# A change to a kernel

A Trainium2 kernel in raw Bass. Each change is traced through the code before it is run; then its result is given, and at the end why.

## The inputs

From the reference program:

~~~python
D_MODEL = 1024
BATCH = 1
SEQ = 256
DEPTH = 1
CHUNK = 64
RWKV_HEAD_DIM = 64
RWKV_WIDTH = D_MODEL
RWKV_HEADS = RWKV_WIDTH // RWKV_HEAD_DIM
CONV_WIDTH = D_MODEL
CONV_KERNEL = 31
DECAY_LORA = D_MODEL // 16
A_LORA = D_MODEL // 16
V_LORA = D_MODEL // 32
G_LORA = D_MODEL // 8
D_FF = -(-8 * D_MODEL // (3 * 256)) * 256
N_IN_COLS = 3 * RWKV_WIDTH + 2 * CONV_WIDTH + 2 * D_MODEL
RMS_EPS = 1e-6
LN_EPS = 1e-5
GN_EPS = 64e-5
DEPTH_2 = 2
N_MIXERS = 2
N_SSD = (DEPTH_2 + 1) // 2
N_FOX = DEPTH_2 // 2
EPS = 1e-6
SSD_EXPAND = 2
SSD_D_INNER = SSD_EXPAND * D_MODEL
SSD_HEAD_DIM = 64
SSD_HEADS = SSD_D_INNER // SSD_HEAD_DIM
SSD_GROUPS = 4
SSD_HPG = SSD_HEADS // SSD_GROUPS
SSD_STATE = 128
SSD_CONV = 4
SSD_CHUNK = 128
SSD_CONV_DIM = SSD_D_INNER + 2 * SSD_GROUPS * SSD_STATE
SSD_IN_DIM = SSD_D_INNER + SSD_CONV_DIM + SSD_HEADS
FOX_HEAD_DIM = 64
FOX_HEADS = D_MODEL // FOX_HEAD_DIM
FOX_D = FOX_HEADS * FOX_HEAD_DIM
FOX_IN_DIM = 4 * FOX_D + FOX_HEADS
def setup_inputs(seed=0):
    out = dict(first_inputs(seed))
    for name, value in second_inputs(seed + 1).items():
        if name != "x":
            out[name + "_2"] = value
    return out
def setup_inputs(seed=0):
    import zlib
    import numpy as np
    out = dict(_drawn_inputs(seed))
    spreads = {}
    factors = {'decay_w1': 4.08,
     'decay_w2': 4.126,
     'k_k': 2.744,
     'gn_b': 8.0,
     'conv_b': 4.208,
     'conv_ln_b': 8.0,
     'mix_norm_g_2': 6.533,
     'ffn_norm_g_2': 8.0,
     'ssd_conv_b_2': 7.052,
     'ssd_d_2': 145.309,
     'ssd_norm_g_2': 8.0,
     'fox_b_f_2': 12.407,
     'fox_q_norm_g_2': 88.845,
     'fox_k_norm_g_2': 34.262,
     'ffn_conv_b_2': 8.0,
     'final_norm_g_2': 22.673}
    for name, (base, spread) in spreads.items():
        noise = np.random.default_rng([zlib.crc32(name.encode()), seed]).standard_normal(out[name].shape)
        drawn = base * np.exp(spread * noise) if base else spread * noise
        out[name] = __import__('jax').numpy.asarray(drawn.astype(out[name].dtype))
    for name, factor in factors.items():
        out[name] = (out[name] * factor).astype(out[name].dtype)
    return out
~~~

## The kernel

This version passes the check below. Parts that the changes do not touch are left out, as marked.

~~~python
from contextlib import ExitStack
import concourse.bass as bass
from concourse import mybir
F32 = mybir.dt.float32
F32R = mybir.dt.float32r
ALU = mybir.AluOpType
ACT = mybir.ActivationFunctionType
AX_X = mybir.AxisListType.X
P = 128
T = 256
D = 1024
KC = D // P
FF = 2816
FC = FF // P
UNIT_COLS = 512
M_PER_UNIT = UNIT_COLS // P
LOOKAHEAD = 3
EXP_MINUS_HALF = 0.6065306597126334
RMS_EPS, LN_EPS, GN_EPS = 1e-6, 1e-5, 64e-5
# ... lines 20 to 26 stand in the diff
GLU_TAPS = 3
MASKED = -1e30
class Layer:
# ... lines 30 to 36 left out
def params_of(a):
    out = []
    for name in ("pre_mix_norm", "post_mix_norm", "pre_ffn_norm", "post_ffn_norm", "mu_rkv", "mu_wag", "decay_w0",
                 "a_0", "k_k", "k_a", "r_k", "gn_w", "gn_b", "conv_dw", "conv_b", "conv_ln_w", "conv_ln_b",
                 "mix_norm_g_2", "ffn_norm_g_2", "ssd_conv_w_2", "ssd_conv_b_2", "ssd_norm_g_2",
                 "ffn_conv_w_2", "ffn_conv_b_2", "final_norm_g_2"):
        ap = a[name]
# ... lines 44 to 50 stand in the diff
    with ctx:
        sems = {}
        def sem(name):
            if name not in sems:
                sems[name] = ctx.enter_context(nc.semaphore(name))
            return sems[name]
        def sb(name, shape, dt=F32):
            return ctx.enter_context(nc.sbuf_tensor(name, shape, dt))
        raw = [sb(f"raw{i}", [P, KC, UNIT_COLS]) for i in range(2)]
        w_hi = [sb(f"w_hi{i}", [P, KC, P], F32R) for i in range(M_PER_UNIT)]
        w_lo = [sb(f"w_lo{i}", [P, KC, P], F32R) for i in range(M_PER_UNIT)]
        x_res = sb("x_res", [P, KC, T])
        x_hi_base = nc.sbuf_base
        x_hi = sb("x_hi", [P, KC, T], F32R)
        x_lo = sb("x_lo", [P, KC, T], F32R)
# ... lines 66 to 69 left out
        ident = sb("ident", [P, P])
        ones = sb("ones", [P, P])
        blk = sb("blk", [P, P])
        tri = sb("tri", [P, P])
        scan_mask = sb("scan_mask", [P, T])
# ... lines 75 to 80 stand in the diff
        bonus = small[0:RWKV_HEADS, :]
        chunk_decay = sb("chunk_decay", [P, KC, NCHUNK])
        heads_col = sb("heads_col", [SSD_HEADS, 4])
        fox_g = sb("fox_g", [P, 4])
# ... lines 85 to 88 left out
        col, n_rows = {}, 0
# ... lines 90 to 93 left out
        par = sb("par", [P, n_rows])
        def slot(i):
            return pj[:, 8 * i:8 * i + 8, :]
        R, K, V, U, GATE, BK, KK, A, TMP, W, G = 0, 1, 2, 3, 4, 5, 7, 8, 9, 10, 11
        ZR, ZC, OUT1 = K, A, R
        SQ = GATE
        mix_tmp, rate_tmp = slot(BK), slot(BK + 1)
# ... lines 101 to 111 stand in the diff
        tmp2 = sub[:, 0:8, :]
        w2 = pj[:, 8 * V:8 * V + 12, :].rearrange("p a b -> p (a b)")
        LORA = 8
# ... lines 115 to 119 left out
        quarter = [slice(CHUNK * r, CHUNK * r + CHUNK) for r in range(4)]
# ... lines 121 to 128 left out
        BLOCK = CHUNK // 2
# ... lines 130 to 135 left out
        SLAB = 4
# ... lines 137 to 174 left out
        NS, FOX_UNITS, O_GROUP = 4, 16, 4
# ... lines 176 to 179 left out
        def fox_unit(i):
            q, r = divmod(i, O_GROUP)
            first = 2 * O_GROUP * (q // 2) + 4 * (r // 2) + r % 2
# ... lines 183 to 186 left out
        pb = [ctx.enter_context(nc.psum_tensor(f"pb{i}", [P, 512], F32)) for i in range(8)]
# ... lines 188 to 192 left out
        acs_dram = nc.dram_tensor("acs_dram", [3, SSD_HEADS, P], F32, kind="Internal").ap()
        sub_in = nc.dram_tensor("sub_in", [CHUNK, P, CHUNK], F32, kind="Internal").ap()
        cum_dram = nc.dram_tensor("cum_dram", [FOX_HEADS, T], F32, kind="Internal").ap()
# ... lines 196 to 243 left out
        landed = [[0, 0], [0, 0]]
        unit, item, evac = 0, 0, 0
        occupant = [[None, None], [None, None]]
        for ly in order:
            ly.u0, ly.item0, ly.evac0 = unit, item, evac
            ly.landed, ly.free = ([], []), ([], [])
            for u in range(len(ly)):
                s = unit % 2
                for half in range(2):
                    landed[s][half] += 16 * ly.dmas[half]
                    ly.landed[half].append(landed[s][half])
                    ly.free[half].append(occupant[s][half])
                    occupant[s][half] = ("w_lo_ready", item + M_PER_UNIT // 2 * (half + 1))
                unit += 1
                item += M_PER_UNIT
                if u % ly.k_split == ly.k_split - 1:
                    evac += M_PER_UNIT
            ly.item1, ly.evac1 = item, evac
        def units(eng, ly, body, lead=0):
# ... lines 263 to 278 left out
        BONUS_MADE, PAIRS_MADE, R_DECAYED, GLU_MADE, INVERSES_MADE = 1, 2, 3, 4, 5
        STATE_ZEROED, GN_SQUARED, GN_ROOTED = 1, 2, 3
        def pe_layer(pe, ly, hi, lo, in_ready, in_base, hook=None, after_two=None, halfway=None, high_first=False):
            def body(u, p, last):
                part = u % ly.k_split if isinstance(u, int) else 0
                k0, nk = (ly.first_k(u), ly.nkc[u]) if isinstance(u, int) else (0, KC)
                first, final = part == 0, part == ly.k_split - 1
                group = u // ly.k_split if isinstance(u, int) else u
                done = 0
                if halfway and isinstance(u, int) and u == 0:
# ... lines 289 to 291 left out
                    for k in range(nk):
# ... lines 293 to 295 left out
                        for m in range(done):
                            if k == 0:
                                pe.wait_ge(sem("w_lo_ready"), ly.item0 + m + 1)
# ... lines 299 to 301 left out
                            mm = pe.matmul(o, w_lo[m][:, k, :], hi[:, k, :], start=False, stop=k == nk - 1)
                            if k == nk - 1:
                                mm.then_inc(sem("block_done"), 1)
                if high_first and isinstance(u, int) and u == 0:
                    done = LOOKAHEAD
                    for m in range(done):
                        pe.wait_ge(sem("evac_done"), ly.evac0 + m + 1)
                        pe.wait_ge(sem("w_lo_ready"), ly.item0 + m + 1)
                    for k in range(nk):
                        pe.wait_ge(sem("x_hi_ready"), in_base + k + 1)
# ... lines 312 to 314 left out
                    for m in range(done):
                        for k in range(nk):
                            if m == 0:
                                pe.wait_ge(sem(in_ready), in_base + k + 1)
                            mm = pe.matmul(pb[m][:, 0:T], w_hi[m][:, k, :], lo[:, k, :], start=False, stop=k == nk - 1)
                        mm.then_inc(sem("block_done"), 1)
                    after_two()
                for m in range(done, M_PER_UNIT):
                    pe.wait_ge(sem("w_lo_ready"), ly.item0 + M_PER_UNIT * u + m + 1)
                    if first:
                        pe.wait_ge(sem("evac_done"), ly.evac0 + M_PER_UNIT * group + m + 1)
                    for k in range(nk):
# ... lines 327 to 331 left out
                        mm = pe.matmul(o, w_lo[m][:, k, :], hi[:, k0 + k, :], start=False, stop=final and k == nk - 1)
                    mm.then_inc(sem("block_done"), 1)
                    if after_two and not done and isinstance(u, int) and (u, m) == (0, 1):
                        after_two()
# ... lines 336 to 341 stand in the diff
            if m % (M_PER_UNIT // 2) == 0:
                half = m // (M_PER_UNIT // 2)
                act.wait_ge(sem(f"landed{s}{half}"), nth(ly, u, p, ly.landed[half]))
# ... lines 345 to 356 stand in the diff
                split(eng, ly, 0, 0, m)
        def split_next(split, eng, ly, nxt, u, p, m, last):
            if m + LOOKAHEAD < M_PER_UNIT:
                split(eng, ly, u, p, m + LOOKAHEAD)
# ... lines 361 to 364 left out
        def act_layer(act, ly, hook=None, lead=0, nxt=None, begin=None):
# ... lines 366 to 373 left out
        def dve_layer(dve, ly, out_block, hook=None, rest_last=False, nxt=None, begin=None, lead=0):
# ... lines 375 to 382 left out
                        dve.wait_ge(sem("block_done"), ly.item0 + M_PER_UNIT * u + m + 1 + BANKS)
# ... lines 384 to 389 left out
        def par_col(name, i):
            c = col[name]
            return par[:, c + i:c + i + 1] if isinstance(i, int) else par[:, bass.ds(c + i, 1)]
        def tile(base, i):
            return pj[:, base + i, :]
        class Chain:
            def __init__(self, eng, name):
                self.eng, self.sem, self.n = eng, sem(name), 0
            def go(self, ins):
                ins.then_inc(self.sem, 1)
                self.n += 1
            def sync(self):
                self.eng.wait_ge(self.sem, self.n)
            def link(self, ins):
                self.go(ins)
                self.sync()
        X_BASE = {0: 0, 1: 4 * KC, 2: 5 * KC, 3: 6 * KC, 4: 7 * KC, "fox": 8 * KC, 5: 9 * KC}
        RSTD_NORM, RSTD_BRANCH = (1, 3, 5, 6, 7, 8, 9), (2, 4)
        def param_pieces(tiles):
            for name, rows, src in par_rows:
                r0 = 0
                while r0 < rows:
# ... lines 412 to 422 stand in the diff
        NORMS = [("pre_mix_norm", 0), ("pre_ffn_norm", 0), ("mix_norm_g_2", 0), ("ffn_norm_g_2", 0),
                 ("mix_norm_g_2", KC), ("ffn_norm_g_2", KC)]
        block = ctx.enter_context(nc.Block())
        @block.sync
        def _(sp):
            sp.dma_start(x_tok, a["x"][0].rearrange("(c p) d -> p c d", p=P)).then_inc(sem("x_loaded"), 16)
            load_params(sp, range(1), "par_first", slice(0, PAR_SHARE))
            for ly in order:
                s0 = ly.u0 % 2
                def body(u, p, last):
                    s = (ly.u0 + p) % 2
                    nk = ly.nkc[u] if isinstance(u, int) else KC
                    for half in range(2):
# ... lines 436 to 438 left out
                        if not isinstance(u, int):
                            sp.wait_ge(sem("w_lo_ready"), ly.item0 + M_PER_UNIT * (u - 2) + M_PER_UNIT // 2 * (half + 1))
                        elif ly.free[half][u]:
                            sp.wait_ge(sem(ly.free[half][u][0]), ly.free[half][u][1])
                        for c, src in parts:
                            sp.dma_start(raw[s][:, 0:nk, c], src).then_inc(sem(f"landed{s}{half}"), 16)
                if ly.name == "down0":
                    sp.wait_ge(sem("w_lo_ready"), L["up0"].item1)
                    sp.dma_start(dt_w, a["ssd_w_in_2"][0].rearrange("(k p) n -> p k n", p=P)[:, :, 5120:5120 + SSD_HEADS]).then_inc(sem("dt_w_loaded"), 16)
                if ly.name == "down1":
                    sp.wait_ge(sem("w_lo_ready"), L["up1"].item1)
# ... lines 450 to 458 left out
                if ly is order[0]:
# ... lines 460 to 463 left out
                    for i, (n, rows) in enumerate((("decay_w2", slice(0, 64)), ("a_2", slice(64, 128)), ("g_2", slice(0, 128)))):
                        sp.dma_start(w2[rows, D * i:D * i + D], a[n][0]).then_inc(sem("small_loaded"), 16)
# ... lines 466 to 472 left out
        def _(pool):
            ch = Chain(pool, "pool_chain")
            go, sync, link = ch.go, ch.sync, ch.link
# ... lines 476 to 478 left out
            pool.nop().then_inc(sem("const_ready"), 1)
# ... lines 480 to 493 left out
                                      pattern=[[-2, KC], [1, RWKV_HEADS]], channel_multiplier=0))
            link(pool.memset(scan_mask[:, :].rearrange("p (c s) -> p c s", s=CHUNK)[:, :, 0:1], 0.0))
# ... lines 496 to 501 stand in the diff
            pool.nop().then_inc(sem("const_ready"), 1)
            def add_squares(n):
                def add(i, j):
                    link(pool.tensor_tensor(sub[:, i:i + 2, :], sub[:, i:i + 2, :], sub[:, j:j + 2, :], ALU.add))
                for i in (0, 4):
                    pool.wait_ge(sem("sq_ready"), KC * n + i + 4)
                    add(i, i + 2)
# ... lines 509 to 520 stand in the diff
            pool.wait_ge(sem("gn_centred"), 4)
            pool.tensor_tensor(tmp2, slot(R), slot(R), ALU.mult).then_inc(sem("pool_stages"), 1)
            pool.wait_ge(sem("gn_root"), 4 + 1)
            pool.tensor_tensor(slot(R), slot(R), slot(TMP), ALU.mult).then_inc(sem("pool_stages"), 1)
# ... lines 525 to 534 left out
            def decay_piece(i):
                c, hq = divmod(i, 8)
                src = acs_dram[c].rearrange("(a h) l -> a (h l)", a=1)[:, 4 * P * hq:4 * P * hq + 4 * P]
                if i >= 2:
                    pool.wait_ge(sem(f"decay_landed{i % 2}"), 16 * (i // 2))
                pool.dma_start(att[i % NATT].rearrange("p h l -> p (h l)"), src.broadcast_to([P, 4 * P])).then_inc(sem(f"decay_landed{i % 2}"), 16)
# ... lines 541 to 548 left out
            for h in range(2):
                src = acs_dram[2].rearrange("(a m t) l -> t a m l", a=1, t=2)[h]
# ... lines 551 to 560 left out
            flat = cum_dram.rearrange("(a h) k -> a (h k)", a=1)
# ... lines 562 to 570 left out
        def _(act):
            ch = Chain(act, "act_chain")
            go, sync, link = ch.go, ch.sync, ch.link
# ... lines 574 to 582 left out
                    act.activation(x_hi[:, k, :], x_res[:, k, :], ACT.Copy, scale=par_col(name, o + k)).then_inc(sem("x_hi_ready"), 1)
# ... lines 584 to 600 left out
            def mix_keep(i, tiles):
                for k in tiles:
                    first = L["rk"].evac0 + KC * i if i < 2 else L["v"].evac0
                    act.wait_ge(sem("evac_done"), first + k + 1 + BANKS)
                    act.activation(slot((R, K, V)[i])[:, k, :], unmixed[i][:, k, :], ACT.Copy,
                                   scale=keep[:, KC * i + k:KC * i + k + 1]).then_inc(sem("mix_kept"), 1)
# ... lines 607 to 626 left out
            def lora_evac(f, dst, bias):
                for j in range(4):
# ... lines 629 to 631 left out
                    if bias:
                        go(act.activation(slot(dst)[:, 2 * j, :], bank[:, 0:T], ACT.Sigmoid, bias=par_col(bias, 2 * j)))
                        act.activation(slot(dst)[:, 2 * j + 1, :], bank[:, T:2 * T], ACT.Sigmoid,
                                       bias=par_col(bias, 2 * j + 1)).then_inc(sem("lora_ready"), 1)
# ... lines 636 to 640 left out
            def v_stages(u, m):
# ... lines 642 to 652 left out
                if i == 3:
                    sync()
                    act.wait_ge(sem("lora_ready"), 8)
                    for k in range(KC):
                        act.activation(rate_tmp[:, k, :], slot(A)[:, k, :], ACT.Identity, scale=par_col("k_a", k),
                                       bias=keep[:, 3 * KC + k:3 * KC + k + 1]).then_inc(sem("mix_kept"), 1)
                if i == 4:
# ... lines 660 to 662 left out
                    act.activation(slot(SQ), slot(SQ), ACT.Exp, scale=-0.5).then_inc(sem("kk_root"), 1)
                if i == 5:
                    act.wait_ge(sem("cum_ready"), KC)
                    act.activation(slot(W), slot(TMP), ACT.Exp, scale=-EXP_MINUS_HALF).then_inc(sem("decay_ready"), 1)
                    act.wait_ge(sem("decay_ready"), 1)
                    act.activation(slot(TMP), slot(TMP), ACT.Exp, scale=EXP_MINUS_HALF).then_inc(sem("decay_ready"), 1)
                if i == 7:
                    act.wait_ge(sem("bonus_done"), 1)
                    act.activation(bonus, pb[4][0:RWKV_HEADS, 0:T], ACT.Copy).then_inc(sem("bonus_ready"), 1)
# ... lines 672 to 681 left out
            act.wait_ge(sem("evac_done"), L["ug"].evac1 + BANKS)
            act.activation(slot(GATE), slot(GATE), ACT.Sigmoid).then_inc(sem("gate_ready"), 1)
            def v_rows(c):
# ... lines 685 to 688 left out
                act.activation(uv[c % 2][0:CHUNK, 512:1024], pb[3][quarter[c % 4], :], ACT.Copy).then_inc(sem("v_rows"), 1)
            def bk_rows(c):
                act.wait_ge(sem("bk_turned"), c + 1)
                if c >= 2:
# ... lines 693 to 718 stand in the diff
                               pb[4 + i][:, :].rearrange("p (t y) -> p y t", y=32), ACT.Copy).then_inc(sem("inverse_rows"), 1)
            v_rows(0)
            bk_rows(0)
            for c in range(NCHUNK):
                act.wait_ge(sem("x_done"), c + 1)
                go(act.activation(x_buf[:, 0], pb[4][:, 0:P].rearrange("p (m v) -> p m v", m=2), ACT.Copy))
                act.activation(x_buf[:, 1], pb[5][:, 0:P].rearrange("p (m v) -> p m v", m=2), ACT.Copy).then_inc(sem("x_rows_a"), 1)
                if c + 1 < NCHUNK:
                    bk_rows(c + 1)
                for j in range(BANKS + Z_EARLY + Z_CHUNK * c, min(BANKS + Z_EARLY + Z_CHUNK * (c + 1), len(L["z"]) * M_PER_UNIT)):
                    z_head(j)
# ... lines 730 to 736 stand in the diff
                if c + 1 < NCHUNK:
                    v_rows(c + 1)
                act.wait_ge(sem("y2_done"), c + 1)
                act.activation(slot(R)[:, :, CHUNK * c:CHUNK * c + CHUNK],
                               pb[7][:, 0:T].rearrange("p (m t) -> p m t", t=CHUNK), ACT.Copy).then_inc(sem("y_out"), 1)
            log_exp()
            act.wait_ge(sem("ln_var"), 1)
            link(act.activation(rs[:, :], pb[6][:, 0:T], ACT.Ln, bias=eps[:, 1:2], scale=1.0 / D))
            act.activation(rs[:, :], rs[:, :], ACT.Exp, scale=-0.5).then_inc(sem("ln_root"), 1)
# ... lines 746 to 757 stand in the diff
            log_exp()
            act.wait_ge(sem("gn_var"), 1)
            for b in range(4):
                act.activation(slot(TMP)[:, 2 * b:2 * b + 2, :], pb[b][:, :], ACT.Ln, bias=eps[:, 2:3], scale=1.0 / HEAD).then_inc(sem("gn_root"), 1)
            act.wait_ge(sem("gn_root"), 4)
            act.activation(slot(TMP), slot(TMP), ACT.Exp, scale=-0.5).then_inc(sem("gn_root"), 1)
            def y_heads(u, m):
                if (u, m) == (0, 1):
                    act.wait_ge(sem("pool_stages"), GN_ROOTED)
                    for k in range(KC):
                        act.activation(slot(R)[:, k, :], slot(R)[:, k, :], ACT.Identity, scale=par_col("gn_w", k),
                                       bias=par_col("gn_b", k)).then_inc(sem("gn_root"), 1)
                if (u, m) == (0, 3):
                    act.wait_ge(sem("mix_in"), KC + 1)
                    for k in range(KC):
                        act.activation(y_hi[:, k, :], slot(R)[:, k, :], ACT.Copy).then_inc(sem("x_hi_ready"), 1)
            act_layer(act, L["conv_out"], y_heads, nxt=L["rwkv_out"])
            def mixed_head(j):
                act.wait_ge(sem("mix_in"), KC + 1 + j + 1)
                act.activation(x_hi[:, j, :], slot(ZC)[:, j, :], ACT.Copy).then_inc(sem("x_hi_ready"), 1)
# ... lines 778 to 782 left out
            def branch_squares(i, first, tiles):
                for k in tiles:
                    act.wait_ge(sem("evac_done"), first + k + 1 + BANKS)
                    act.activation(sub[:, k, :], tile(64 if i else 0, k), ACT.Square).then_inc(sem("osq_ready"), 1)
# ... lines 787 to 798 left out
            def ffn(n, up, down, nxt=None, down_hook=None):
                src = g_tile if n == 0 else c_tile
# ... lines 801 to 820 left out
            def down0_hook(u, m):
                first = L["down0"].evac0
# ... lines 823 to 838 left out
            def xbc_hook(u, m):
# ... lines 840 to 843 left out
                act.activation(tile_of(j), conv_in[m], ACT.Identity, scale=par_col("ssd_conv_w_2", (SSD_TAPS - 1) * SSD_XBC + j),
                               bias=par_col("ssd_conv_b_2", j)).then_inc(sem("xbc_begun"), 1)
# ... lines 846 to 947 left out
                act.activation(x_hi[:, k, :], o_fox[:, k, :], ACT.Copy).then_inc(sem("x_hi_ready"), 1)
# ... lines 949 to 986 left out
            act.wait_ge(sem("block_done"), L["fox_out"].item1 + BANKS)
# ... lines 988 to 996 left out
        def _(dve):
# ... lines 998 to 1003 left out
                    dve.wait_ge(sem("x_hi_ready"), X_BASE[n] + k + 1)
# ... lines 1005 to 1090 left out
                    dve.nop().then_inc(sem("dve_stages"), 1)
# ... lines 1092 to 1106 left out
                    dve.nop().then_inc(sem("dve_stages"), 1)
# ... lines 1108 to 1112 left out
                    dve.nop().then_inc(sem("dve_stages"), 1)
# ... lines 1114 to 1128 left out
            def slab(out, left, right, i):
                r = slice(SLAB * i, SLAB * i + SLAB)
                rows = left[:, r, :].unsqueeze(2).broadcast_to([P, SLAB, BLOCK, BLOCK])
# ... lines 1132 to 1161 left out
            def z_rests(first, last):
                for j in range(first, min(last, len(L["z"]) * M_PER_UNIT)):
                    z_rest(j)
            def z_evac(first, last):
# ... lines 1166 to 1172 stand in the diff
            dve_layer(dve, L["ug"], scaled(lambda j: tile(24, j)), ug_hook, nxt=L["z"])
            z_rest(LOOKAHEAD)
            done = 1 + SUB_STEPS * (M_PER_UNIT * len(L["ug"]) - SUB_BLOCK)
            substitute(done, done + 1)
# ... lines 1177 to 1197 stand in the diff
                    dve.wait_ge(sem("y2_done"), c - 1)
                for h in range(2):
                    go(tt(g_buf[c % 2][:, h::2, :], pb[h][64:128, :].rearrange("s (m n) -> s m n", n=64),
                          g_mask[64:128, :].unsqueeze(1).broadcast_to([64, 8, 64]), ALU.mult))
                sync()
                dve.nop().then_inc(sem("g_masked"), 1)
            def scale_keys(c):
                if c:
                    dve.wait_ge(sem("bk_turned"), c)
                tt(keys_scaled, bk[:, :, c, :, :].rearrange("p k j s -> p k (j s)"),
                   chunk_decay[:, :, c:c + 1].broadcast_to([P, KC, 2 * CHUNK]), ALU.mult).then_inc(sem("bk_scaled"), 1)
            def state_sum(c):
                dve.wait_ge(sem("s_done"), c + 1)
                sync()
                tt(state, state, pb[6][:, :].rearrange("k (m v) -> k m v", v=64), ALU.add).then_inc(sem("state_ready"), 1)
            mask_products(0)
# ... lines 1214 to 1223 stand in the diff
                    z_evac(Z_EARLY + Z_CHUNK * c + i, Z_EARLY + Z_CHUNK * c + i + 1)
                    if c:
                        z_rests(made + i, made + i + 1)
                if c == NCHUNK - 2:
                    dve.wait_ge(sem("ln_mean"), 1)
                    link(ts(rs[:, :], pb[6][:, 0:T], 1.0 / D, None, ALU.mult))
                if c + 1 == NCHUNK:
                    link(tt(cv, cv, rs[:, :].unsqueeze(1).broadcast_to([P, KC, T]), ALU.subtract))
                    dve.nop().then_inc(sem("ln_centred"), 1)
# ... lines 1233 to 1235 left out
                if c + 1 < NCHUNK:
                    dve.wait_ge(sem("y1_done"), c + 1)
                    go(tt(state, state, chunk_decay[:, :, c:c + 1].broadcast_to([P, KC, 64]), ALU.mult))
                    mask_products(c + 1)
# ... lines 1240 to 1248 stand in the diff
            def mix_rest(i, tiles, src, hi, lo):
                for k in tiles:
                    dve.wait_ge(sem("x_hi_ready"), KC * (i + 1) + k + 1)
                    tt(lo[:, k, :], slot(src)[:, k, :], hi[:, k, :].bitcast(F32), ALU.subtract).then_inc(sem("x_lo_ready"), 1)
            dve.wait_ge(sem("ln_root"), 1)
            for k in range(KC):
                tt(cv[:, k, :], cv[:, k, :], rs[:, :], ALU.mult).then_inc(sem("ln_ready"), 1)
            dve.wait_ge(sem("gn_mean"), 1)
            for b in range(4):
                yb = y[:, 2 * b:2 * b + 2, :].rearrange("p k t -> p (k t)")
# ... lines 1259 to 1268 stand in the diff
                      slot(V)[:, 2 * b:2 * b + 2, :].rearrange("p k t -> p (k t)"), pb[4 + b][:, :], ALU.mult))
            def gate_conv(u, m):
                o = slot(ZC)[:, M_PER_UNIT * u + m, :]
                tt(o, o, pb[m][:, 0:T], ALU.mult).then_inc(sem("evac_done"), 1)
            def gn_steps(u, m):
# ... lines 1274 to 1278 left out
                if i == 3:
                    link(tt(y, y, slot(G), ALU.mult))
                    dve.nop().then_inc(sem("mix_in"), 1)
# ... lines 1282 to 1285 left out
            def gate_rwkv(u, m):
# ... lines 1287 to 1289 left out
                tt(o, o, z, ALU.add).then_inc(sem("mix_in"), 1)
# ... lines 1291 to 1518 left out
                dve.wait_ge(sem("x_hi_ready"), X_BASE["fox"] + k + 1)
# ... lines 1520 to 1555 left out
                    dve.wait_ge(sem("block_done"), L["fox_g"].item0 + j + 1 + BANKS)
# ... lines 1557 to 1582 left out
        def _(pe):
# ... lines 1584 to 1596 left out
            def feature_sums(o, src):
                for k in range(KC):
                    ins = mm(o, ones[:, :], src[:, k, :], start=k == 0, stop=k == KC - 1)
                return ins
# ... lines 1601 to 1604 left out
                pe.nop().then_inc(sem("block_done"), 1)
# ... lines 1606 to 1626 left out
            def lora_products(f):
                rows, src, mid = lora_rows[f]
# ... lines 1629 to 1648 left out
                    pe.wait_ge(sem("dve_stages"), BONUS_MADE)
# ... lines 1650 to 1653 left out
            def lower_products(u, m):
                if M_PER_UNIT * u + m != LAB_BLOCK:
                    return
                pe.wait_ge(sem("dve_stages"), PAIRS_MADE)
                pe.wait_ge(sem("bonus_ready"), 1)
                for c in range(NCHUNK):
                    if c >= 2:
                        pe.wait_ge(sem("lab_ready"), c - 1)
                    for h in range(RWKV_HEADS):
                        k, rows = h // 2, slice(64 * (h % 2), 64 * (h % 2) + 64)
# ... lines 1664 to 1671 left out
                    pe.wait_ge(sem("w_lo_ready"), ly.item0 + j + 1)
# ... lines 1673 to 1678 left out
                    ins.then_inc(sem("block_done"), 1)
            def z_out(last):
                pe.wait_ge(sem("evac_done"), L["z"].evac0 + BANKS + min(last, len(L["z"]) * M_PER_UNIT))
# ... lines 1682 to 1684 left out
            def chunk_products(c):
                if c == 0:
                    pe.wait_ge(sem("dve_stages"), R_DECAYED)
# ... lines 1688 to 1690 left out
                for h in range(RWKV_HEADS):
                    m, rows = h // 2, slice(64 * (h % 2), 64 * (h % 2) + 64)
# ... lines 1693 to 1705 left out
                ins.then_inc(sem("bk_turned"), 1)
            pe.wait_ge(sem("lab_ready"), NCHUNK)
            z_blocks(0, Z_EARLY)
# ... lines 1709 to 1722 stand in the diff
                for j in range(INV_GROUP):
                    for r in range(4):
                        pick = ident[:, :].rearrange("p (y r h) -> p r y h", r=4, h=2)[:, r]
                        ins = mm(pb[4 + i][quarter[r], 32 * j:32 * j + 32], mt[:, :, INV_GROUP * i + j], pick, start=True, stop=True)
                ins.then_inc(sem("inverse_turned"), 1)
            chunk_keys(0)
            pe.wait_ge(sem("inverse_rows"), CHUNK // INV_GROUP)
            for c in range(NCHUNK):
# ... lines 1731 to 1740 left out
                for h in range(RWKV_HEADS):
                    m, rows = h // 2, side[h % 2]
# ... lines 1743 to 1750 left out
                for h in range(RWKV_HEADS):
                    m, rows = h // 2, side[h % 2]
                    ins = mm(pb[7][rows, CHUNK * m:CHUNK * m + CHUNK], state[rows, m, :], slot(R)[rows, m, t],
                             start=m == 0, stop=False, skip_group_check=True)
# ... lines 1755 to 1762 stand in the diff
                    ins = mm(pb[4][quarter[r], P * i + 64 * (h % 2):P * i + 64 * (h % 2) + 64], inverse[quarter[r], c, i, h % 2, :],
                             x_buf[quarter[r], h % 2, i, :], start=True, stop=True)
                ins.then_inc(sem("u_done"), 1)
                if c + 1 < NCHUNK:
# ... lines 1767 to 1776 left out
                for h in range(RWKV_HEADS):
                    ins = mm(pb[7][64 * (h % 2):64 * (h % 2) + 64, CHUNK * (h // 2):CHUNK * (h // 2) + CHUNK],
# ... lines 1779 to 1785 stand in the diff
            for h in range(RWKV_HEADS):
                m = h // 2
                ins = mm(pb[4 + m // 2][64 * (h % 2):64 * (h % 2) + 64, T * (m % 2):T * (m % 2) + T],
                         ident[0:RWKV_HEADS, h:h + 1].broadcast_to([RWKV_HEADS, 64]), bonus, start=True, stop=True)
# ... lines 1790 to 1939 left out
                    pe.wait_ge(sem("w_lo_ready"), gates.item0 + j + 1)
# ... lines 1941 to 1946 left out
                    ins.then_inc(sem("block_done"), 1)
# ... lines 1948 to 2003 left out
~~~

## The check

Each version is built for the chip and then run in the instruction-level simulator with its race detector on. The run must end, and the outputs must be finite and agree with the reference within bounds. A version can fail by a data race, a semaphore race, a deadlock, NaN or inf, wrong values, a read of memory that it has not written, or a refusal by the build. The simulator fills memory that was never written with NaN and refuses most reads of bytes that still belong to an earlier tile.

## Change 1, to the kernel above

~~~diff
--- before.py
+++ after.py
@@ -20,7 +20,7 @@
 RWKV_HEADS, HEAD = 16, 64
 CHUNK = 32
 NCHUNK = T // CHUNK
-CONV_TAPS = 31
+CONV_TAPS, TAP_GROUP, QUARTERS = 31, 8, 4
 SSD_INNER, SSD_HEADS, SSD_GROUPS, SSD_TAPS = 2048, 32, 4, 4
 SSD_Z, SSD_XBC = SSD_INNER // P, (SSD_INNER + 2 * SSD_GROUPS * P) // P
 FOX_HEADS = 16
@@ -44,7 +44,10 @@
         names = " ".join(f"d{i}" for i in range(len(ap.shape)))
         flat = ap.rearrange(f"{names} -> ({names})")
         n = flat.shape[0] // P
-        out.append((name, n, flat.rearrange("(n p) -> n p", p=P)))
+        rows = flat.rearrange("(n p) -> n p", p=P)
+        if name == "conv_dw":
+            rows = flat.rearrange("(n a c i) -> n c a i", a=QUARTERS, c=QUARTERS, i=CHUNK)
+        out.append((name, n, rows))
     return out
 def build(nc, a, out):
     ctx = ExitStack()
@@ -75,6 +78,7 @@
         g_mask = sb("g_mask", [P, 2 * CHUNK])
         head_sel = sb("head_sel", [P, KC, RWKV_HEADS])
         eps = sb("eps", [P, 3])
+        ident_q = sb("ident_q", [P, CHUNK])
         rs = sb("rs", [P, T])
         rstd = sb("rstd", [P, T])
         small = sb("small", [SSD_HEADS, T])
@@ -101,11 +105,14 @@
         unmixed = [slot(BK), slot(BK + 1), sub[:, 0:8, :]]
         y_hi = nc.alloc_sbuf_tensor_at("y_hi", [P, KC, T], F32R, offset=arena_base + 8 * BK * T * 4)
         y_lo = nc.alloc_sbuf_tensor_at("y_lo", [P, KC, T], F32R, offset=arena_base + 8 * (BK + 1) * T * 4)
-        PE_TILES, NDIAG, DIAG_LEAD = 3, 12, 8
-        diag = [slot(ZC)[:, i // 2, P * (i % 2):P * (i % 2) + P] for i in range(NDIAG)]
+        CV, LN_TMP = U, GATE
+        TAP_GROUPS = -(-CONV_TAPS // TAP_GROUP)
+        def tap_range(b):
+            return max(0, CONV_TAPS - TAP_GROUP * (b + 1)), CONV_TAPS - TAP_GROUP * b
+        def tap_blocks(i):
+            v = slot((A, GATE)[i % 4 // 2])[:, 4 * (i % 2):4 * (i % 2) + 4, :].rearrange("p a b -> p (a b)")
+            return v.rearrange("p (t c i) -> p t c i", c=QUARTERS, i=CHUNK)
         Z_EARLY, Z_CHUNK = 2, 2
-        DVE_TAPS = (4, 4, 3, 3, 3, 3)
-        DVE_EARLY = CONV_TAPS - sum(DVE_TAPS)
         LAB_BLOCK, SUB_BLOCK, SUB_STEPS = 5, 9, 2
         x_tok = pj[:, 40:48, :].rearrange("p a b -> p (a b)").rearrange("p (c d) -> p c d", c=2)
         par_tok = pj[:, 48:52, :].rearrange("p a b -> p (a b)")[:, 0:par_tiles * P].rearrange("p (t c) -> p t c", c=P)
@@ -336,6 +343,12 @@
                     if hook:
                         hook(u, m)
             units(pe, ly, body, lead=2)
+        def raw_block(ly, s, nk, m):
+            if ly.name == "ug":
+                return raw[s][:, 0:nk, :].rearrange("p k (a c i) -> p k a c i", c=QUARTERS, i=CHUNK)[:, :, :, m, :]
+            return raw[s][:, 0:nk, m * P:(m + 1) * P]
+        def split_out(ly, w, nk):
+            return w[:, 0:nk, :].rearrange("p k (a i) -> p k a i", i=CHUNK) if ly.name == "ug" else w[:, 0:nk, :]
         def act_head(act, ly, u, p, m):
             s = (ly.u0 + p) % 2
             nk = ly.nkc[u] if isinstance(u, int) else KC
@@ -345,12 +358,12 @@
             if ly.name == "lora_in" and m == 2:
                 act.wait_ge(sem("lora_steps"), 5)
             act.wait_ge(sem("block_done"), ly.item0 + M_PER_UNIT * u + m + 1)
-            act.activation(w_hi[m][:, 0:nk, :], raw[s][:, 0:nk, m * P:(m + 1) * P], ACT.Copy).then_inc(sem("w_hi_ready"), 1)
+            act.activation(split_out(ly, w_hi[m], nk), raw_block(ly, s, nk, m), ACT.Copy).then_inc(sem("w_hi_ready"), 1)
         def dve_rest(dve, ly, u, p, m):
             s = (ly.u0 + p) % 2
             nk = ly.nkc[u] if isinstance(u, int) else KC
             dve.wait_ge(sem("w_hi_ready"), ly.item0 + M_PER_UNIT * u + m + 1)
-            dve.tensor_tensor(w_lo[m][:, 0:nk, :], raw[s][:, 0:nk, m * P:(m + 1) * P], w_hi[m][:, 0:nk, :].bitcast(F32),
+            dve.tensor_tensor(split_out(ly, w_lo[m], nk), raw_block(ly, s, nk, m), split_out(ly, w_hi[m], nk).bitcast(F32),
                               ALU.subtract).then_inc(sem("w_lo_ready"), 1)
         def ahead(split, eng, ly):
             for m in range(LOOKAHEAD):
@@ -412,11 +425,15 @@
                     t, p0 = divmod(col[name] + r0, P)
                     m = min(rows - r0, P - p0)
                     if t in tiles:
-                        yield t, p0, m, src[r0:r0 + m, :]
+                        if name == "conv_dw":
+                            for q in range(QUARTERS):
+                                yield t, p0, m, slice(CHUNK * q, CHUNK * q + CHUNK), src[r0 // QUARTERS:(r0 + m) // QUARTERS, :, q, :]
+                        else:
+                            yield t, p0, m, slice(0, P), src[r0:r0 + m, :]
                     r0 += m
         def load_params(eng, tiles, signal, share=slice(None)):
-            for t, p0, m, src in list(param_pieces(tiles))[share]:
-                eng.dma_start(par_tok[p0:p0 + m, t, :], src).then_inc(sem(signal), 16)
+            for t, p0, m, c, src in list(param_pieces(tiles))[share]:
+                eng.dma_start(par_tok[p0:p0 + m, t, c], src).then_inc(sem(signal), 16)
         PAR_SHARE = 6
         def n_pieces(tiles):
             return len(list(param_pieces(tiles)))
@@ -496,6 +513,7 @@
             sync()
             for b in range(4):
                 rows = slice(32 * b, 32 * b + 32)
+                link(pool.tensor_copy(ident_q[rows, :], ident[rows, rows]))
                 link(pool.tensor_copy(g_mask[rows, 0:CHUNK], tri[rows, rows]))
                 link(pool.tensor_tensor(g_mask[rows, CHUNK:2 * CHUNK], tri[rows, rows], ident[rows, rows], ALU.subtract))
             sync()
@@ -509,12 +527,28 @@
                 add(0, 4)
                 pool.tensor_tensor(sub[:, 0, :], sub[:, 0, :], sub[:, 1, :], ALU.add).then_inc(sem("sq_added"), 1)
             add_squares(0)
+            def tap_weights(i):
+                h, b = divmod(i, TAP_GROUPS)
+                t0, t1 = tap_range(b)
+                c0 = col["conv_dw"]
+                w = par[:, c0 + KC * t0:c0 + KC * t1].rearrange("p (t k) -> p t k", k=KC)[:, :, QUARTERS * h:QUARTERS * h + QUARTERS]
+                shape = [P, t1 - t0, QUARTERS, CHUNK]
+                if i >= 4:
+                    pool.wait_ge(sem("tap_summed"), i - 3)
+                pool.tensor_tensor(tap_blocks(i)[:, 0:t1 - t0], ident_q[:, :].unsqueeze(1).unsqueeze(1).broadcast_to(shape),
+                                   w.unsqueeze(3).broadcast_to(shape), ALU.mult).then_inc(sem("tap_ready"), 1)
+            pool.wait_ge(sem("dve_stages"), PAIRS_MADE)
+            for i in range(2):
+                tap_weights(i)
             pool.wait_ge(sem("lab_ready"), NCHUNK)
             pool.wait_ge(sem("bonus_ready"), 1)
             pool.dma_start(sub_in, lab_t).then_inc(sem("sub_dma"), 16)
             pool.wait_ge(sem("sub_dma"), 16)
             pool.wait_ge(sem("mixed"), 3 * KC)
             pool.dma_start(lt, sub_in.rearrange("s y t -> y s t")).then_inc(sem("sub_dma"), 16)
+            pool.wait_ge(sem("dve_stages"), GLU_MADE)
+            for i in range(2, 2 * TAP_GROUPS):
+                tap_weights(i)
             pool.wait_ge(sem("dve_stages"), INVERSES_MADE)
             link(pool.memset(state, 0.0))
             pool.nop().then_inc(sem("pool_stages"), 1)
@@ -693,26 +727,16 @@
                     act.wait_ge(sem("y2_done"), c - 1)
                 go(act.activation(bk_t[c % 2][:, 0:512], pb[0][0:64, :], ACT.Copy))
                 act.activation(bk_t[c % 2][:, 512:1024], pb[1][0:64, :], ACT.Copy).then_inc(sem("bk_rows"), 1)
-            def tap_weights(k, first, last):
-                for s in range(first, last):
-                    n = CONV_TAPS * k + s
-                    if n >= NDIAG:
-                        act.wait_ge(sem("tap_summed"), n - NDIAG + 1)
-                    act.activation(diag[n % NDIAG], ident[:, :], ACT.Copy, scale=par_col("conv_dw", KC * (CONV_TAPS - 1 - s) + k)).then_inc(sem("tap_ready"), 1)
-            def conv_tile(k):
-                act.wait_ge(sem("tap_summed"), CONV_TAPS * (k + 1))
-                act.activation(slot(GATE)[:, k, :], pb[4 + k % 2][:, 0:T], ACT.Identity, bias=par_col("conv_b", k)).then_inc(sem("conv_ready"), 1)
-            act.wait_ge(sem("dve_stages"), PAIRS_MADE)
-            tap_weights(0, 0, NDIAG)
+            def conv_half(h):
+                act.wait_ge(sem("tap_summed"), TAP_GROUPS * (h + 1))
+                for a in range(QUARTERS):
+                    k = QUARTERS * h + a
+                    act.activation(slot(CV)[:, k, :], pb[4 + a][:, 0:T], ACT.Identity, bias=par_col("conv_b", k)).then_inc(sem("conv_ready"), 1)
             act.wait_ge(sem("dve_stages"), GLU_MADE)
             for j in range(BANKS, BANKS + Z_EARLY):
                 z_head(j)
-            tap_weights(0, NDIAG, CONV_TAPS)
-            for k in range(1, PE_TILES):
-                tap_weights(k, 0, DIAG_LEAD)
-                conv_tile(k - 1)
-                tap_weights(k, DIAG_LEAD, CONV_TAPS)
-            conv_tile(PE_TILES - 1)
+            for h in range(2):
+                conv_half(h)
             for i in range(CHUNK // INV_GROUP):
                 act.wait_ge(sem("inverse_turned"), i + 1)
                 act.activation(inverse[:, :, :, :, INV_GROUP * i:INV_GROUP * (i + 1)].rearrange("p c m h t -> p (c m h) t"),
@@ -730,7 +754,7 @@
                 if c + 1 == NCHUNK:
                     ahead(act_head, act, L["conv_out"])
                     act.wait_ge(sem("ln_centred"), 1)
-                    act.activation(slot(U), slot(GATE), ACT.Square).then_inc(sem("ln_sq"), 1)
+                    act.activation(slot(LN_TMP), slot(CV), ACT.Square).then_inc(sem("ln_sq"), 1)
                 act.wait_ge(sem("u_done"), c + 1)
                 go(act.activation(u_rows(c, 2), u_out(2), ACT.Copy))
                 act.activation(u_rows(c, 3), u_out(3), ACT.Copy).then_inc(sem("u_rows_a"), 1)
@@ -746,12 +770,12 @@
             for k in range(KC):
                 act.wait_ge(sem("ln_ready"), k + 1)
                 w, s = par_col("conv_ln_w", k), par_col("conv_ln_b", k)
-                go(act.activation(slot(U)[:, k, :], slot(GATE)[:, k, :], ACT.Sigmoid, scale=w, bias=s))
-                act.activation(slot(TMP)[:, k, :], slot(GATE)[:, k, :], ACT.Identity, scale=w, bias=s).then_inc(sem("ln_sig"), 1)
+                go(act.activation(slot(LN_TMP)[:, k, :], slot(CV)[:, k, :], ACT.Sigmoid, scale=w, bias=s))
+                act.activation(slot(TMP)[:, k, :], slot(CV)[:, k, :], ACT.Identity, scale=w, bias=s).then_inc(sem("ln_sig"), 1)
             sync()
             for k in range(KC):
                 act.wait_ge(sem("mix_in"), k + 1)
-                act.activation(x_hi[:, k, :], slot(GATE)[:, k, :], ACT.Copy).then_inc(sem("x_hi_ready"), 1)
+                act.activation(x_hi[:, k, :], slot(CV)[:, k, :], ACT.Copy).then_inc(sem("x_hi_ready"), 1)
             for i in (ZC, ZR):
                 act.wait_ge(sem("evac_done"), L["z"].evac1 + BANKS)
                 act.activation(slot(i), slot(i), ACT.Sigmoid).then_inc(sem("z_ready"), 1)
@@ -1166,7 +1190,7 @@
                 for j in range(first, min(last, len(L["z"]) * M_PER_UNIT)):
                     dve.wait_ge(sem("block_done"), L["z"].item0 + j + 1 + BANKS)
                     if j == KC:
-                        dve.wait_ge(sem("tap_summed"), CONV_TAPS * PE_TILES)
+                        dve.wait_ge(sem("tap_summed"), 2 * TAP_GROUPS)
                     o = slot(ZR)[:, j, :] if j < KC else slot(ZC)[:, j - KC, :]
                     tt(o, z_bank(j), rstd[:, :], ALU.mult).then_inc(sem("evac_done"), 1)
             dve_layer(dve, L["v"], scaled(lambda j: unmixed[2][:, j, :]), v_hook, nxt=L["ug"])
@@ -1177,21 +1201,11 @@
             dve.wait_ge(sem("gate_ready"), 1)
             link(tt(slot(U), slot(U), slot(GATE), ALU.mult))
             dve.nop().then_inc(sem("dve_stages"), 1)
+            z_evac(0, Z_EARLY)
             substitute(done + 1, (done + SUB_TOTAL) // 2)
-            z_evac(0, Z_EARLY)
             z_rests(BANKS, BANKS + Z_EARLY)
             substitute((done + SUB_TOTAL) // 2, SUB_TOTAL)
             dve.nop().then_inc(sem("dve_stages"), 1)
-            def conv_taps(first, last):
-                for s in range(first, min(last, CONV_TAPS)):
-                    for k in range(PE_TILES, KC):
-                        w = par_col("conv_dw", KC * (CONV_TAPS - 1 - s) + k)
-                        o, c = slot(GATE)[:, k, :], slot(U)[:, k, :]
-                        if s == 0:
-                            go(ts(o, c, w, par_col("conv_b", k), ALU.mult, ALU.add))
-                        else:
-                            go(stt(o[:, s:T], c[:, 0:T - s], w, o[:, s:T], ALU.mult, ALU.add))
-                    sync()
             def mask_products(c):
                 dve.wait_ge(sem("g_done"), c + 1)
                 if c >= 2:
@@ -1214,10 +1228,8 @@
             scale_keys(0)
             dve.wait_ge(sem("pool_stages"), STATE_ZEROED)
             dve.nop().then_inc(sem("state_ready"), 1)
-            conv_taps(0, DVE_EARLY - 3)
             scale_keys(1)
-            conv_taps(DVE_EARLY - 3, DVE_EARLY)
-            cv = slot(GATE)
+            cv = slot(CV)
             for c in range(NCHUNK):
                 made = BANKS + Z_EARLY + Z_CHUNK * (c - 1)
                 for i in range(Z_CHUNK):
@@ -1240,9 +1252,6 @@
                     state_sum(c)
                 if c + 2 < NCHUNK:
                     scale_keys(c + 2)
-                conv_taps(DVE_EARLY + sum(DVE_TAPS[:c]), DVE_EARLY + sum(DVE_TAPS[:c + 1]))
-                if c == NCHUNK - 3:
-                    dve.nop().then_inc(sem("conv_ready"), 1)
             ahead(dve_rest, dve, L["conv_out"])
             dve.wait_ge(sem("y_out"), NCHUNK)
             y = slot(R)
@@ -1259,10 +1268,10 @@
                 stt(yb, pb[b][:, :], -1.0 / HEAD, yb, ALU.mult, ALU.add).then_inc(sem("gn_centred"), 1)
             for k in range(KC):
                 dve.wait_ge(sem("ln_sig"), k + 1)
-                tt(cv[:, k, :], slot(TMP)[:, k, :], slot(U)[:, k, :], ALU.mult).then_inc(sem("mix_in"), 1)
+                tt(cv[:, k, :], slot(TMP)[:, k, :], slot(LN_TMP)[:, k, :], ALU.mult).then_inc(sem("mix_in"), 1)
                 if k:
-                    mix_rest(0, [k - 1], GATE, x_hi, x_lo)
-            mix_rest(0, [KC - 1], GATE, x_hi, x_lo)
+                    mix_rest(0, [k - 1], CV, x_hi, x_lo)
+            mix_rest(0, [KC - 1], CV, x_hi, x_lo)
             dve.wait_ge(sem("bonus_out"), 1)
             for b in range(4):
                 go(tt(slot(W)[:, 2 * b:2 * b + 2, :].rearrange("p k t -> p (k t)"),
@@ -1709,14 +1718,22 @@
             pe.wait_ge(sem("evac_done"), L["ug"].evac1 + BANKS)
             chunk_products(0)
             pe.wait_ge(sem("dve_stages"), GLU_MADE)
-            for k in range(PE_TILES):
-                if k >= 2:
-                    pe.wait_ge(sem("conv_ready"), k - 1)
-                for s in range(CONV_TAPS):
-                    pe.wait_ge(sem("tap_ready"), CONV_TAPS * k + s + 1)
-                    mm(pb[4 + k % 2][:, s:T], diag[(CONV_TAPS * k + s) % NDIAG], slot(U)[:, k, 0:T - s],
-                       start=s == 0, stop=s == CONV_TAPS - 1, skip_group_check=True).then_inc(sem("tap_summed"), 1)
-            pe.wait_ge(sem("conv_ready"), PE_TILES)
+            z_out(Z_EARLY)
+            for i in range(2 * TAP_GROUPS):
+                h, b = divmod(i, TAP_GROUPS)
+                t0, t1 = tap_range(b)
+                pe.wait_ge(sem("tap_ready"), i + 1)
+                for tap in reversed(range(t0, t1)):
+                    shift = CONV_TAPS - 1 - tap
+                    for a in range(QUARTERS):
+                        if h and shift == 0:
+                            pe.wait_ge(sem("conv_ready"), a + 1)
+                        for c in range(QUARTERS):
+                            ins = mm(pb[4 + a][quarter[c], shift:T], tap_blocks(i)[quarter[a], tap - t0, c, :],
+                                     slot(U)[quarter[a], QUARTERS * h + c, 0:T - shift],
+                                     start=shift == 0, stop=tap == 0, skip_group_check=True)
+                ins.then_inc(sem("tap_summed"), 1)
+            pe.wait_ge(sem("conv_ready"), KC)
             pe.wait_ge(sem("dve_stages"), INVERSES_MADE)
             z_out(Z_EARLY)
             for i in range(CHUNK // INV_GROUP):
@@ -1755,8 +1772,7 @@
                 ins.then_inc(sem("y1_done"), 1)
                 if c == NCHUNK - 2:
                     z_out(len(L["z"]) * M_PER_UNIT)
-                    pe.wait_ge(sem("conv_ready"), PE_TILES + 1)
-                    feature_sums(pb[6][:, 0:T], slot(GATE)).then_inc(sem("ln_mean"), 1)
+                    feature_sums(pb[6][:, 0:T], slot(CV)).then_inc(sem("ln_mean"), 1)
                 pe.wait_ge(sem("x_rows_a"), c + 1)
                 for h in range(RWKV_HEADS):
                     i, r = h // 8, h // 2 % 4
@@ -1779,7 +1795,7 @@
                              uv[q][:, 64 * h:64 * h + 64], g_buf[q][:, h, 0:CHUNK], start=False, stop=h >= 14, skip_group_check=True)
                 ins.then_inc(sem("y2_done"), 1)
             pe.wait_ge(sem("ln_sq"), 1)
-            feature_sums(pb[6][:, 0:T], slot(U)).then_inc(sem("ln_var"), 1)
+            feature_sums(pb[6][:, 0:T], slot(LN_TMP)).then_inc(sem("ln_var"), 1)
             pe.wait_ge(sem("y_out"), NCHUNK)
             head_sums(slot(R), 0).then_inc(sem("gn_mean"), 1)
             pe.wait_ge(sem("ln_root"), 1)
~~~

### Trace

1. The diff in order:
- Constants: `TAP_GROUP` 8, `QUARTERS` 4.
- `params_of`: `conv_dw` rows are viewed as `n c a i`.
- New SBUF tile `ident_q` [128, 32].
- `diag` is replaced by `tap_blocks` in slots A and GATE. `CV` is U, `LN_TMP` is GATE.
- `raw_block` and `split_out`: for layer `ug`, block m takes strided columns of `raw[s]`.
- `act_head` and `dve_rest` use these views.
- `param_pieces` and `load_params` make four column pieces per `conv_dw` piece.
- Pool fills `ident_q` and makes tap weights (`tap_ready`).
- ACT: `conv_half` evacuates banks 4 to 7, and layer norm reads CV.
- DVE: its share of the taps is removed and `z_evac(0, Z_EARLY)` moves up.
- PE: 32x32 tap matmuls, `tap_summed` per group, extra `z_out`; the norm sums change source.

2. Parameter rows. The names before `conv_dw` give 32 + 48 + 7·8 = 136 rows if `col` follows that list. `conv_dw` then has 248 rows: (p0 8, m 120) in tile 1 and (0, 128) in tile 2. Both r0 values, 0 and 120, and both m divide by 4, so `src[r0 // 4:(r0 + m) // 4]` takes 30 and 32 groups. Row r = 8·tap + 4h + c, column 32a + i, holds channel 512h + 128a + 32c + i. The source piece is [30, 4, 32] and the target [120, 32]: equal element counts and the same order. Whether the builder wants equal rank is not printed. `n_pieces` counts the same generator, and tile 0 holds no `conv_dw` piece, so `PAR_SHARE` keeps its meaning.

3. Channel layout of U. For `ug`, `raw_block` gives block m the columns 128a + 32m + i. Output tile 4u + m, partition 32a + i, is channel 512u + 128a + 32m + i. U tiles 0..7 and gate tiles 8..15 share the permutation, so `U * GATE` pairs the right channels. This matches the parameter layout in step 2.

4. Tap ranges. `tap_range(0)` is 23..31, then 15..23, 7..15, and 0..7 for b = 3: 31 taps in all. Half a slot is 4·256 = 1024 floats, which is 8 taps · 4 · 32. Group 3 uses 7 taps. Group i = 4 reuses group 0's bytes after `tap_summed >= 1`; i = 7 waits for 4. The ring closes.

5. Could the tap matmuls mix accumulation groups or row tiles? Row tile a writes only `pb[4 + a]`; column tile c writes quadrant c. The Trainium skill, on PSUM, says `first_mm` clears a bank per 32-partition quadrant, and that different row tiles must not share a bank. At tap 30, shift 0, each (a, c) has its own start over columns 0:256. At tap 29, shift 1, it adds onto 1:256. At tap 0, shift is 30. No group clears another's bits and no two row tiles meet in a bank. The weight tap = 30 − shift matches the removed index.

6. Evacuation. `conv_half(0)` waits for `tap_summed >= 4` and overwrites U tiles 0..3 while PE reads tiles 4..7 for h = 1. For h = 1 the start in bank 4 + a waits for `conv_ready >= a + 1`. `conv_half(1)` waits for 8 and raises `conv_ready` to 8 = KC. Reading and writing U in place is ordered.

7. Slot hazards. Groups 0 and 1 go to A after `PAIRS_MADE`, the wait the removed ACT writes into A had. Groups 2 and 3 go to GATE after `GLU_MADE`, which follows a `link` on the product reading GATE. Z tiles land in A only from j = 8, after `tap_summed >= 8`. `ident_q` is written on Pool's own chain with `link`. These close.

8. Early z. PE calls `z_out(2)` before the taps. DVE now does `z_evac(0, 2)` right after signalling `GLU_MADE`, ahead of the long substitution. `z_blocks(0, Z_EARLY)` is issued before PE's GLU wait, so no cycle shows.

9. The split of raw columns. Question: do the waits in `act_head` cover the columns that `raw_block` now reads? The waits are unchanged:
`if m % (M_PER_UNIT // 2) == 0:`, `half = m // (M_PER_UNIT // 2)`, `act.wait_ge(sem(f"landed{s}{half}"), ...)`.
The loads are `sp.dma_start(raw[s][:, 0:nk, c], src).then_inc(sem(f"landed{s}{half}"), 16)`: all k, a column slice c per part. Before the change blocks 0 and 1 read columns 0:256 after half 0, and blocks 2 and 3 read 256:512 after half 1. The bookkeeping agrees: half h is reusable at `item + M_PER_UNIT // 2 * (half + 1)`.

10. By hand for `ug`, m = 0: columns 0:32, 128:160, 256:288, 384:416. The wait names only half 0, so the last two ranges belong to half 1. For m = 1: 32:64, 160:192, 288:320, 416:448, with no wait of its own. Only m = 2 waits for half 1. The ACT copies for m = 0 and 1 therefore read 256:512 ranges with nothing printed ordering them after half 1's DMA. Queue order does not help: the Trainium skill, on DMA, says only the full completion count shows the data has landed, and completion is not FIFO per issuing engine. Half 1 is a different DMA with a different semaphore.

11. The other direction. SP refills half 0 of slot s once `w_lo_ready` reaches the item after block 1. Blocks 2 and 3 of the old unit still read columns 64:96, 96:128, 192:224 and 224:256 of half 0, in ACT's copy and in DVE's subtraction. With `LOOKAHEAD` 3, ACT may already have copied block 2, but DVE's `w_lo` for blocks 2 and 3 comes after the count SP waits for. That write is unordered with those reads too.

12. Could left-out lines 436 to 438, which form `parts`, give `ug` a load matching the new view? The diff touches neither them nor the layer definitions, and the passing code needed half 0 to supply 0:256 and half 1 to supply 256:512. The wait on half 1 stays at m = 2 and the release counts are unchanged. The printed lines point to halves by column.

13. Weighing. Indexing, accumulation flags, the tap ring and the in-place evacuation hold. The raw column view breaks the half-by-half protocol in both directions, for each `ug` unit, early in the run and on any schedule of an order-based detector. Stale weights would also spoil values, but the unordered access is met first. The rank difference in the parameter DMA stays a smaller uncertainty. The forecast is a data race on `raw[s]` between the half-1 load and ACT's copy of `ug` block 0.

Verdict before the run: it fails with a data race (chance of passing: 7 in 100).

### Result

The version failed with a data race.

~~~text
RaceCondition: Single-core race (core 0)
READ(raw1) without proper synchronization with prior op WRITE(raw1) that updates landed11 to 64, but this READ only waited on landed11 >= 48. The prior op is SDMA packets on HWDGE queue of SP (qSPDynamicHW) engines 0,1,2,3,4,5,6,7,8,9,10,11,12,13,14,15 (#48 on engine 0).
Prior Instruction I-119 :  SP DMACopy wait:S[w_lo_ready]>=24 out=[dt.float32@raw1_set+256:[[4096, 128], [512, 8], [1, 256]]] in=[dt.float32@in_w_in_dram_set+3328:[[7168, 128], [917504, 8], [1, 256]]] queue=qSPDynamicHW mode=Copy oob_is_err=True cce_op=AluOpType.bypass single_packet=False ant_dge_precooked=True  update:S[landed11]+=16
Current Instruction I-1137 : ACT Activation wait:S[block_done]>=29 out=[dt.float32r@w_hi0_set:[[1024, 128], [1, 1024]]] in=[dt.float32@raw1_set:[[4096, 128], [128, 32], [1, 32]], 0, 1, 0] func=ActivationFunctionType.Copy  update:S[w_hi_ready]++1
~~~

## Trying a fix

Steps 9 to 11 found this. In the message, the load of `raw1` column 256 that takes `landed11` to 64 is `ug`'s half 1; ACT's read into `w_hi0`, at `block_done>=29`, had waited only for 48. Block 0 must wait for both halves, and both must stay occupied through block 3.

~~~diff
--- before.py
+++ after.py
@@ -249,4 +249,6 @@
         layer("up2", gate_up(up2[1][:, 0:FF], up2[1][:, FF:2 * FF]), [KC] * 11)
         layer("down2", k_split(down2[1], down_kc, 3), down_kc * 2, k_split=3)
+        def release_after(ly, half):
+            return M_PER_UNIT if ly.name == "ug" else M_PER_UNIT // 2 * (half + 1)
         landed = [[0, 0], [0, 0]]
         unit, item, evac = 0, 0, 0
@@ -261,5 +263,5 @@
                     ly.landed[half].append(landed[s][half])
                     ly.free[half].append(occupant[s][half])
-                    occupant[s][half] = ("w_lo_ready", item + M_PER_UNIT // 2 * (half + 1))
+                    occupant[s][half] = ("w_lo_ready", item + release_after(ly, half))
                 unit += 1
                 item += M_PER_UNIT
@@ -354,6 +356,6 @@
             nk = ly.nkc[u] if isinstance(u, int) else KC
             if m % (M_PER_UNIT // 2) == 0:
-                half = m // (M_PER_UNIT // 2)
-                act.wait_ge(sem(f"landed{s}{half}"), nth(ly, u, p, ly.landed[half]))
+                for half in range(2) if ly.name == "ug" else (m // (M_PER_UNIT // 2),):
+                    act.wait_ge(sem(f"landed{s}{half}"), nth(ly, u, p, ly.landed[half]))
             if ly.name == "lora_in" and m == 2:
                 act.wait_ge(sem("lora_steps"), 5)
@@ -455,5 +457,5 @@
                             continue
                         if not isinstance(u, int):
-                            sp.wait_ge(sem("w_lo_ready"), ly.item0 + M_PER_UNIT * (u - 2) + M_PER_UNIT // 2 * (half + 1))
+                            sp.wait_ge(sem("w_lo_ready"), ly.item0 + M_PER_UNIT * (u - 2) + release_after(ly, half))
                         elif ly.free[half][u]:
                             sp.wait_ge(sem(ly.free[half][u][0]), ly.free[half][u][1])
~~~

ACT reads `ug` block 0 only after both loads, and DVE follows through `w_hi_ready`. SP refills either half only after all four `w_lo` subtractions, including when the next layer takes the slot. The stricter release uses a count half 1 already awaited, so no wait cycle appears. The remaining risk is a fault hidden by the early race: slot A's last two tiles, banks 6 and 7 during the taps, or left-out readers of U and GATE. Chance of passing: 77 in 100.

The patched version passed the check.

The run confirms the cure in the simulator; the patched version was not run on a chip. Block 0 of `ug` needs both halves; the repeated wait at m = 2 is merely redundant. Given up for `ug` are the copies of blocks 0 and 1 during half 1's load and the early refill of half 0. Whether `ug` reaches the non-integer branch rests on the left-out `units`.

## Why change 1 failed

The rule comes from the Trainium skill's page on DMA: only the full completion count of a DMA shows that its data has landed. A block must therefore wait for every half it reads, and a half may be refilled only after its last reader. In the earlier kernel block m read `m * P:(m + 1) * P`, so blocks 0 and 1 stayed inside half 0 and its wait covered them. A chip could split stale weights, so it is exposed too (not run).

The trace in hindsight. The forecast was right, and step 10 decided it.

Step 12 rested on the left-out lines that form `parts`; the message settles that doubt for the reported load, since I-119 loads 256 contiguous columns at offset 256. Step 2's doubt about operand rank in the parameter DMA is settled for the build, because the program reached the simulator.

Step 11 named a second fault, the early refill of half 0. The message does not show it. The patched version closes it through `release_after`, which releases half 0 of a `ug` unit only at `item + M_PER_UNIT`.

To carry over. When a change turns a contiguous column slice of a buffer loaded in halves into a strided one, list which halves each block now reads. Then check, for each half, that its landing wait stands before the first block that reads it, and that its release count covers the last block that reads it.
